# A change to a kernel

A Trainium2 kernel in raw Bass. Each change is traced through the code before it is run; then its result is given, and at the end why.

## The inputs

From the reference program:

~~~python
D_MODEL = 1024
BATCH = 1
SEQ = 1024
DEPTH = 1
DEC_BATCH = 8
DEC_SEQ = 1
PAST_LEN = 2048
PAGE_SIZE = 128
HEAD_DIM = 64
N_HEADS = D_MODEL // HEAD_DIM
N_KV_HEADS = 4
GROUP = N_HEADS // N_KV_HEADS
D_ATTN = N_HEADS * HEAD_DIM
D_KV = N_KV_HEADS * HEAD_DIM
D_RNN = D_MODEL
RNN_BLOCKS = 16
RNN_BLOCK = D_RNN // RNN_BLOCKS
RNN_CONV = 4
RG_C = 8.0
D_FF = ((8 * D_MODEL // 3 + 127) // 128) * 128
FFN_CONV = 3
META_TOKENS = 16
BLOCK = 128
EPS = 1e-6
SB_SCALE = 1.0 / math.sqrt(HEAD_DIM)
SB_BIAS_INIT = -8.0
D_IN = D_ATTN + 2 * D_KV + 2 * D_RNN + 2 * D_MODEL
SPLITS = (D_ATTN, D_ATTN + D_KV, D_ATTN + 2 * D_KV, D_ATTN + 2 * D_KV + D_RNN,
          D_ATTN + 2 * D_KV + 2 * D_RNN)
kernel_name = 'hybrid_stickbreak_rglru_convffn_step'
~~~

The reference program's inputs, by name, type and shape:

~~~text
x_prompt: float32 [1, 1024, 1024]
x_sample: float32 [8, 1, 1024]
cache_k: float32 [1, 160, 128, 4, 64]
cache_v: float32 [1, 160, 128, 4, 64]
page_table: int32 [8, 16]
state_rnn_h: float32 [1, 8, 1024]
state_rnn_conv: float32 [1, 8, 3, 1024]
state_ffn_conv: float32 [1, 8, 2, 5632]
meta_tokens: float32 [16, 1024]
g_mix: float32 [1, 1024]
w_in: float32 [1, 1024, 5632]
sb_bias: float32 [1, 16]
w_rnn_conv: float32 [1, 4, 1024]
b_rnn_conv: float32 [1, 1024]
w_rgate: float32 [1, 16, 64, 64]
b_rgate: float32 [1, 1024]
w_igate: float32 [1, 16, 64, 64]
b_igate: float32 [1, 1024]
rglru_lambda: float32 [1, 1024]
w_out: float32 [1, 1024, 1024]
g_ffn: float32 [1, 1024]
w_up: float32 [1, 1024, 5632]
w_ffn_conv: float32 [1, 3, 5632]
b_ffn_conv: float32 [1, 5632]
w_down: float32 [1, 2816, 1024]
g_final: float32 [1024]
~~~

## The kernel

This version passes the check below. Parts that the changes do not touch are left out, as marked.

~~~python
import concourse.bass as bass
from concourse import mybir
from contextlib import ExitStack
F32, F32R, BF16, I32 = mybir.dt.float32, mybir.dt.float32r, mybir.dt.bfloat16, mybir.dt.int32
ALU, ACT = mybir.AluOpType, mybir.ActivationFunctionType
P = 128
D = 1024
KT = D // P
SEQ, META, DEC = 1024, 16, 8
HD, HEADS, KVH = 64, 16, 4
PROMPT = META + SEQ
FIRST = DEC
LAST = DEC + PROMPT
COLS = 1050
CHUNKS = 3
CW = COLS // CHUNKS
TILES = 9
HEAD_ROWS = DEC + META
K_COL, V_COL, XR_COL, GR_COL, GA_COL, GB_COL = 1024, 1280, 1536, 2560, 3584, 4608
DFF = 2816
FT = DFF // P
EPS = 1e-6
PAGES, PAGE, N_PHYS = 16, 128, 160
R_CONVSTATE, R_H0, R_CONVW, R_CONVB, R_BR, R_BI, R_LAM, R_GMIX, R_GFFN, N_ROWS = 0, 24, 32, 36, 37, 38, 39, 40, 41, 42
F_STATE, F_W, F_B, F_ROWS = 0, 16, 19, 20
def token_tile(t):
    return (0, HEAD_ROWS) if t == 0 else (HEAD_ROWS + P * (t - 1), P)
def tiles_for_chunk(c):
    return next(t + 1 for t in range(TILES) if t == TILES - 1 or sum(token_tile(t)) >= CW * (c + 1))
def nth(turn, per_turn, index, credit=0):
    return turn * per_turn + (index + 1 + credit)
class Chain:
    def __init__(self, eng, sem):
        self.eng, self.sem, self.base, self.n = eng, sem, 0, 0
    def turn(self, base, i, per_turn):
        self.base, self.n = base + i * per_turn, 0
    def mark(self, ins):
        ins.then_inc(self.sem, 1)
        self.n += 1
    def step(self, ins):
        self.mark(ins)
        self.eng.wait_ge(self.sem, self.base + self.n)
def project(pe, out, w_hi, w_lo, x_hi, x_lo, col):
    return project_part(pe, out, w_hi, w_lo, x_hi, x_lo, col, 0, KT)
def project_part(pe, out, w_hi, w_lo, x_hi, x_lo, col, k0, k1):
    last = None
    for k in range(k0, k1):
        for w, x in ((w_hi, x_hi), (w_hi, x_lo), (w_lo, x_hi)):
            last = pe.matmul(out, w[:, k, :], x[:, k, col:col + CW],
                             start=(k == 0 and w is w_hi and x is x_hi), stop=(k == KT - 1 and w is w_lo))
    return last
def phase_qkv(nc, g, sem):
    ctx = ExitStack()
    with ctx:
        sb = lambda name, shape, dt=F32: ctx.enter_context(nc.sbuf_tensor(name, shape, dt))
        pb = lambda name, shape: ctx.enter_context(nc.psum_tensor(name, shape, F32))
# ... lines 57 to 106 left out
        with nc.Block() as block:
            @block.sync
            def _(sp):
                def load_w(slot, index, col):
                    sp.wait_ge(w_lo_ready, index)
                    sp.dma_start(w_raw[:, slot, :, :], w_view[:, :, bass.ds(col, P)]).then_inc(w_in[slot], 16)
                sp.sem_inc(q_stored[0], 32)
                sp.sem_inc(q_stored[1], 32)
                for r, n, src in ((R_CONVSTATE, 24, g.state_rnn_conv.rearrange("o s j d -> (o s j) d")),
                                  (R_H0, 8, g.state_rnn_h[0]), (R_CONVW, 4, g.w_rnn_conv[0]),
# ... lines 117 to 134 left out
                with sp.Fori(0, KT // 2, 1) as i:
                    for s in range(2):
                        load_w(s, nth(i, 2, s) + 2, i * (2 * P) + (2 + s) * P)
                        sp.wait_ge(q_cols, nth(i, 2, s))
                        for h in range(2):
                            sp.dma_start(g.q_scr[bass.ds(i * 4 + 2 * s + h, 1), 0:HD, :].rearrange("a p c -> p (a c)"),
                                         q_stage[HD * h:HD * (h + 1), s, FIRST:LAST]).then_inc(q_stored[s], 16)
                for n in (10, 11):
                    load_w(n % 2, n + 1, P * n)
                for j in range(2):
                    sp.wait_ge(proj_out, 2 + CHUNKS * (KT + j + 1))
                    for h in range(2):
                        sp.dma_start(g.k_scr[2 * j + h, :, :],
                                     kv_ch[HD * h:HD * (h + 1), j, FIRST:LAST]).then_inc(k_stored, 16)
                for t in range(TILES):
                    sp.wait_ge(kv_out, t + 1)
# ... lines 151 to 172 left out
            def _(pool):
                pool.sem_inc(w_lo_ready, 2)
                pool.memset(g.ident[:, :], 0.0).then_inc(consts, 1)
                pool.memset(g.tri[:, :], 1.0).then_inc(consts, 1)
# ... lines 177 to 188 left out
                def low_part(slot, index):
                    pool.wait_ge(w_hi_ready, index)
                    pool.tensor_tensor(w_lo[:, slot, :, :], w_raw[:, slot, :, :],
                                       w_hi[:, slot, :, :].bitcast(F32), ALU.subtract).then_inc(w_lo_ready, 1)
# ... lines 193 to 196 left out
            def _(act):
                own = Chain(act, act_step)
                act.sem_inc(proj_out, 2)
                def square(t):
                    _, nr = token_tile(t)
                    act.wait_ge(x_in[t], 32 if t == 0 else 16)
                    if t >= 2:
                        act.wait_ge(squared, t - 1)
                    act.activation(junk[0:nr, t % 2, :], x_tok[0:nr, t, :], ACT.Square,
                                   accum_out=stat[0:nr, 0, t:t + 1]).then_inc(squared, 1)
                def high_part(slot, chunks, turn):
                    act.wait_ge(w_in[slot], turn)
                    act.wait_ge(proj_done, chunks)
                    act.activation(w_hi[:, slot, :, :], w_raw[:, slot, :, :], ACT.Copy).then_inc(w_hi_ready, 1)
# ... lines 211 to 225 left out
                def evacuate(bank, index, out, scale):
                    act.wait_ge(proj_done, index + 6)
                    act.activation(out, proj[:, bank, 0:CW], ACT.Copy, scale=scale).then_inc(proj_out, 1)
# ... lines 229 to 306 left out
            def _(pe):
                pe.sem_inc(proj_done, 6)
                pe.wait_ge(consts, 3)
                pe.wait_ge(rows_in, 16 * 9)
# ... lines 311 to 325 left out
                def tile(slot, index, first_chunk, base):
                    pe.wait_ge(w_lo_ready, index + 2)
                    for c in range(CHUNKS):
                        n = first_chunk + c
                        pe.wait_ge(proj_out, base + n + 1)
                        last = project(pe, proj[:, n % 2, 0:CW], w_hi[:, slot], w_lo[:, slot],
                                       g.n_hi, g.n_lo, CW * c)
                        last.then_inc(proj_done, 1)
# ... lines 334 to 345 left out
BLOCK_ORDER = (8, 0, 7, 1, 6, 2, 5, 3, 4)
UNITS = tuple((a, b) for a in range(2) for b in BLOCK_ORDER)
SLOTS = len(UNITS)
Z_AT = (0, 1040, 1056, 0, 144, 928, 1200, 0, 400, 928, 0, 16, 928, 1072, 0, 272, 1040, 1440)
Z_RING = 1968
Z_BANK_AT = {0: 1040, 1: 1024, 2: 1024, 3: 1024}
LAG = 2
SUMS_RING = 2096
def unit(s):
    a, b = UNITS[s]
    return (a, b, 0, META, META) if b == 0 else (a, b, META + P * (b - 1), P, META + P * b)
def key_groups(b):
    blocks = [(m, META + P * (m - 1), P) for m in range(1, b + 1)] + [(0, 0, META)]
    return [blocks[n:n + 4] for n in range(0, len(blocks), 4)]
GROUPS_TO = [0]
for _, _b in UNITS:
    GROUPS_TO.append(GROUPS_TO[-1] + len(key_groups(_b)))
GROUPS = GROUPS_TO[-1]
CHUNK_ORDER = [(w, c) for w in ("xr", "ga", "gr") for c in range(CHUNKS)] + \
    [("rg", 0), ("gb", 0), ("ig", 0), ("rg", 1), ("gb", 1), ("ig", 1), ("rg", 2), ("gb", 2), ("ig", 2)]
STEPS_EARLY = (8, 8, 6, 6, 6, 6, 6, 6, 6, 6, 4, 4)
PLACES = []
# ... lines 368 to 377 left out
def chunks_of(s):
    return [n for place in PLACES[s] for n, _, k1 in place if k1 == KT]
def keys_of(s):
    return unit(s)[4] if 0 <= s < SLOTS else 0
def soft_at(s):
    return 0 if s % 2 == 0 else SUMS_RING - keys_of(s)
def pos_at(s):
    at = keys_of(s) if s % 2 == 0 else keys_of(s + 1)
    assert at + keys_of(s) <= (SUMS_RING - keys_of(s + 1) if s % 2 == 0 else soft_at(s))
    return at
def score_banks(s):
    at = Z_BANK_AT.get(unit(s)[1], 0)
    return set(range(at // 512, (at + keys_of(s) - 1) // 512 + 1))
def phase_mix(nc, g, sem):
    ctx = ExitStack()
    with ctx:
        sb = lambda name, shape, dt=F32: ctx.enter_context(nc.sbuf_tensor(name, shape, dt))
        pb = lambda name, shape: ctx.enter_context(nc.psum_tensor(name, shape, F32))
# ... lines 396 to 405 left out
        w_t = sb("b_w_t", [P, 2, 4, P])
        xr = sb("b_xr", [P, COLS])
        xc = sb("b_xc", [P, COLS])
        gr = sb("b_gr", [P, COLS])
# ... lines 410 to 426 left out
        p_av = pb("b_p_av", [P, 512])
        p_kt = pb("b_p_kt", [P, 512])
        p_zd = p_av[:, 256:512].rearrange("p (h n) -> p h n", n=PAGES)
        p_td = p_kt[:, 0:256].rearrange("p (h n) -> p h n", n=PAGES)
        p_vd = p_kt[:, 0:16].rearrange("p (a h) -> p a h", a=2)
        w_in = [sem(f"b_w_in{s}") for s in range(2)]
        q_arr = [sem(f"b_q_arr{s}") for s in range(2)]
        k_arr, v_arr, gw_arr = sem("b_k_arr"), sem("b_v_arr"), sem("b_gw_arr")
        page_arr = [sem(f"b_page_arr{s}") for s in range(2)]
        page_used = sem("b_page_used")
        inits = sem("b_inits")
        w_hi_ready = sem("b_w_hi_ready")
        w_lo_ready = sem("b_w_lo_ready")
        proj_done = sem("b_proj_done")
        proj_out = sem("b_proj_out")
        qk_done = sem("b_qk_done")
        z_copied = sem("b_z_copied")
        pos_done = sem("b_pos_done")
        soft_done = sem("b_soft_done")
        summed = sem("b_summed")
        arg_ready = sem("b_arg_ready")
        w_ready = sem("b_w_ready")
        wt_turned = sem("b_wt_turned")
        wt_out = sem("b_wt_out")
        av_group = sem("b_av_group")
        av_out = sem("b_av_out")
        kt_out = sem("b_kt_out")
        zd_done = sem("b_zd_done")
        zd_read = sem("b_zd_read")
        posd_done = sem("b_posd_done")
        softd_done = sem("b_softd_done")
        laterd_done = sem("b_laterd_done")
        td_done = sem("b_td_done")
        argd_ready = sem("b_argd_ready")
        wd_ready = sem("b_wd_ready")
        vd_added = sem("b_vd_added")
        att_out = sem("b_att_out")
        xc_ready = sem("b_xc_ready")
        tail_done = sem("b_tail_done")
        tail_act = sem("b_tail_act")
        act_step = sem("b_act_step")
        dve_step = sem("b_dve_step")
        gated = sem("b_gated")
        root_used = sem("b_root_used")
        masks = sem("b_masks")
        passed = sem("b_passed")
        w_view = g.w_in.rearrange("o (k p) c -> p (o k) c", p=P)
        T_GR, T_GA, T_GB, T_R, T_I, T_Y, T_SQRT, T_LN, T_A, T_RS, TAIL = range(11)
        with nc.Block() as block:
            @block.sync
            def _(sp):
                def load_w(slot, index, col):
                    sp.wait_ge(w_lo_ready, index)
                    sp.dma_start(w_raw[:, slot, :, :], w_view[:, :, bass.ds(col, P)]).then_inc(w_in[slot], 16)
                def load_pages(i, j):
                    cache = g.cache_k if j < 8 else g.cache_v
                    numbers = [sp.value_load(g.table[0:1, bass.ds(i * PAGES + (2 * (j % 8) + n), 1)],
                                             min_val=0, max_val=N_PHYS - 1) for n in range(2)]
                    sp.wait_ge(page_used, nth(i, 16, j))
                    for n in range(2):
                        src = cache[0].rearrange("n t h d -> n t (h d)")[bass.ds(numbers[n], 1), :, :]
                        sp.dma_start(page[:, j % 2, n, :], src.rearrange("a t c -> (a t) c"))\
                          .then_inc(page_arr[j % 2], 16)
                def load_q(i, a):
                    sp.wait_ge(qk_done, nth(i, SLOTS, 9 * a + 8))
                    sp.dma_start(q_in[:, a, :], g.q_scr[bass.ds(i * 2 + a, 1), :, :]
                                 .rearrange("a p c -> p (a c)")).then_inc(q_arr[a], 16)
                load_w(0, 1, XR_COL)
                sp.wait_ge(inits, 7)
                with sp.Fori(0, KT, 1) as i:
                    group = i // 2
                    load_q(i, 0)
                    load_pages(i, 0)
                    load_q(i, 1)
                    sp.dma_start(k_in[0:HD, :], g.k_scr[bass.ds(group, 1), :, :]
                                 .rearrange("a p c -> p (a c)")).then_inc(k_arr, 16)
                    load_w(1, nth(i, 4, 1), i * P + GA_COL)
                    sp.wait_ge(av_group, nth(i, GROUPS, GROUPS - 1))
                    sp.dma_start(v_in[0:META, 0, :], g.v_scr[0:META, bass.ds(group * HD, HD)]).then_inc(v_arr, 16)
                    sp.dma_start(v_in[:, 1:TILES, :], g.v_scr[META:PROMPT, bass.ds(group * HD, HD)]
                                 .rearrange("(t p) d -> p t d", p=P)).then_inc(v_arr, 16)
                    load_pages(i, 1)
                    sp.wait_ge(proj_done, nth(i, SLOTS, SLOTS - 1))
                    for n, w in ((0, g.w_rgate), (1, g.w_igate)):
                        for h in range(2):
                            sp.dma_start(gate_w[HD * h:HD * (h + 1), n, HD * h:HD * (h + 1)],
                                         w[0, bass.ds(i * 2 + h, 1), :, :].rearrange("a p c -> p (a c)"))\
                              .then_inc(gw_arr, 16)
                    load_w(0, nth(i, 4, 2), i * P + GR_COL)
                    for j in range(2, 16):
                        load_pages(i, j)
# ... lines 518 to 522 left out
            def _(pool):
                pool.sem_inc(w_lo_ready, 2)
                for n, (part, value) in enumerate(((z[:, 0:P], 0.0), (gate_w[:, :, :], 0.0), (k_in[HD:HD + 1, :], 1.0),
                                                   (xc[:, LAST:COLS], 0.0), (zd[:, :, :], 0.0),
# ... lines 527 to 532 left out
                def low_part(slot, index):
                    pool.wait_ge(w_hi_ready, index)
                    pool.tensor_tensor(w_lo[:, slot, :, :], w_raw[:, slot, :, :],
                                       w_hi[:, slot, :, :].bitcast(F32), ALU.subtract).then_inc(w_lo_ready, 1)
# ... lines 537 to 541 left out
            def _(act):
                own = Chain(act, act_step)
                act.sem_inc(proj_out, 2)
                def high_part(slot, chunks, turns):
                    act.wait_ge(w_in[slot], turns)
                    act.wait_ge(proj_done, chunks)
                    act.activation(w_hi[:, slot, :, :], w_raw[:, slot, :, :], ACT.Copy).then_inc(w_hi_ready, 1)
                def tail_step(i, out, in_, func, after=None, **kw):
                    if after is not None:
                        act.wait_ge(tail_act, nth(i, TAIL, after))
                    act.activation(out, in_, func, **kw).then_inc(tail_act, 1)
                def gates(i):
                    ga = g.mix[:, bass.ds(i + 1, 1), :].rearrange("p a c -> p (a c)")
                    act.wait_ge(proj_out, nth(i, SLOTS, SLOTS - 2, 2))
                    tail_step(i, gr[:, :], gr[:, :], ACT.Gelu_apprx_tanh)
                    tail_step(i, ga, ga, ACT.Tanh, scale=0.5)
                    tail_step(i, gb[:, :], gb[:, :], ACT.Tanh, scale=0.5)
                    tail_step(i, rg[:, :], rg[:, :], ACT.Tanh, bias=rc[:, 2:3], scale=0.5)
                def tail(i):
                    act.wait_ge(proj_out, nth(i, SLOTS, SLOTS - 1, 2))
                    tail_step(i, ig[:, :], ig[:, :], ACT.Tanh, bias=rc[:, 3:4], scale=0.5)
                    act.wait_ge(gated, nth(i, 1, 0))
                    tail_step(i, gr[:, :], rg[:, :], ACT.Tanh, T_R, bias=rc[:, 1:2], scale=rc[:, 1:2])
                    tail_step(i, xr[:, :], gr[:, :], ACT.Sqrt, T_Y, scale=2.0)
                    act.preload_act_table_set("natural_log_exp_and_others")
                    tail_step(i, gr[:, :], gr[:, :], ACT.Ln, T_SQRT, bias=1.0)
                def late_tail(i, s):
                    if s == 0:
                        tail_step(i, rg[:, :], rg[:, :], ACT.Exp, bias=rc[:, 0:1], scale=rc[:, 0:1])
                    if s == 1:
                        tail_step(i, gr[:, :], gr[:, :], ACT.Exp, T_LN, scale=-0.5)
# ... lines 573 to 577 left out
                def slots(i, first):
                    own.turn(0, i, 2 * SLOTS + 2)
                    for s in range(SLOTS + LAG):
# ... lines 581 to 599 left out
                        for n in chunks_of(s):
# ... lines 601 to 604 left out
                            else:
                                out = {"xr": xr, "gr": gr, "gb": gb, "rg": rg, "ig": ig}[what][:, cols]
                            if n == 0 and not first:
                                act.wait_ge(root_used, nth(i, 1, 0) - 1)
                            if n == 6 and not first:
                                act.wait_ge(tail_done, nth(i, 1, 0) - 1)
                            act.wait_ge(proj_done, nth(i, SLOTS, n, SLOTS))
                            act.activation(out, p_proj[:, n % 2, 0:CW], ACT.Copy).then_inc(proj_out, 1)
                        if not first:
                            late_tail(i - 1, s)
                        if s == 8:
                            act.wait_ge(zd_read, nth(i, 1, 0))
                            own.step(act.activation(softd[:, :, :], zd[:, :, :], ACT.Abs))
                            own.step(act.activation(softd[:, :, :], softd[:, :, :], ACT.Exp, scale=-1.0))
                            act.activation(softd[:, :, :], softd[:, :, :], ACT.Ln, bias=1.0).then_inc(softd_done, 1)
                        if s == 11:
                            act.wait_ge(argd_ready, nth(i, 1, 0))
                            act.activation(zd[:, :, :], zd[:, :, :], ACT.Exp).then_inc(wd_ready, 1)
                    assert own.n == 2 * SLOTS + 2
                    tail(i)
                slots(0, True)
                with act.Fori(1, KT, 1) as i:
                    slots(i, False)
                for s in range(2):
                    late_tail(KT - 1, s)
            @block.vector
            def _(dve):
                own = Chain(dve, dve_step)
                for s, n in ((z_copied, 2), (summed, 2), (arg_ready, 1), (wt_out, 1), (av_out, 1),
                             (vd_added, 1)):
                    dve.sem_inc(s, n)
                dve.wait_ge(inits, 7)
                dve.wait_ge(masks, 2)
                def turn_out(i, s, n):
                    a, b, q0, nq, nk = unit(s)
                    q = GROUPS_TO[s] + n
                    blocks = key_groups(b)[n]
                    full = [m for m, _, size in blocks if size == P]
                    dve.wait_ge(wt_turned, nth(i, GROUPS, q, GROUPS))
                    dve.wait_ge(av_group, nth(i, GROUPS, q - 2, GROUPS))
                    if full and len(blocks) > len(full):
                        dve.tensor_copy(w_t[:, q % 2, 0:len(full), 0:nq], p_wt[:, 0:len(full), 0:nq])
                    if len(blocks) > len(full):
                        r = len(full)
                        dve.tensor_copy(w_t[0:META, q % 2, r, 0:nq], p_wt[0:META, r, 0:nq]).then_inc(wt_out, 1)
                    else:
                        dve.tensor_copy(w_t[:, q % 2, 0:len(full), 0:nq], p_wt[:, 0:len(full), 0:nq])\
                           .then_inc(wt_out, 1)
                def values_out(i, s):
                    a, b, q0, nq, nk = unit(s)
                    dve.wait_ge(av_group, nth(i, GROUPS, GROUPS_TO[s + 1] - 1, GROUPS))
                    rows = slice(HD * a, HD * (a + 1))
                    dve.tensor_copy(g.mix[rows, bass.ds(i, 1), FIRST + q0:FIRST + q0 + nq]
                                    .rearrange("p a c -> p (a c)"),
                                    p_av[rows, P * (s % 2):P * (s % 2) + nq]).then_inc(av_out, 1)
                def conv(i, s):
                    cw = lambda j: pc[:, R_CONVW + j:R_CONVW + j + 1]
                    cb = pc[:, R_CONVB:R_CONVB + 1]
                    if s == 4:
                        own.mark(dve.tensor_copy(pc[:, :], g.par[:, bass.ds(i, 1), :].rearrange("p a r -> p (a r)")))
                        own.mark(dve.tensor_copy(rc[:, :], g.rates[:, :, bass.ds(i, 1)].rearrange("p r a -> p (r a)")))
                        dve.wait_ge(proj_out, nth(i, SLOTS, 2, 2))
                        own.mark(dve.tensor_copy(g.x_out[:, bass.ds(i, 1), 0:DEC].rearrange("p a c -> p (a c)"),
                                                 xr[:, 0:DEC]))
                        own.step(dve.tensor_copy(g.x_out[:, bass.ds(i, 1), DEC:DEC + 3].rearrange("p a c -> p (a c)"),
                                                 xr[:, LAST - 3:LAST]))
                        own.step(dve.tensor_scalar(xc[:, 0:DEC], xr[:, 0:DEC], cw(3), cb, ALU.mult, ALU.add))
                        for j in range(3):
                            own.step(dve.scalar_tensor_tensor(xc[:, 0:DEC], pc[:, R_CONVSTATE + j:R_CONVSTATE + 24:3],
                                                              cw(j), xc[:, 0:DEC], ALU.mult, ALU.add))
                    if s == 5:
                        own.step(dve.memset(xr[:, FIRST - 3:FIRST], 0.0))
                        own.step(dve.tensor_scalar(xc[:, FIRST:LAST], xr[:, FIRST:LAST], cw(3), cb,
                                                   ALU.mult, ALU.add))
                    if s in (7, 8, 10):
                        j = {7: 2, 8: 1, 10: 0}[s]
                        ins = dve.scalar_tensor_tensor(xc[:, FIRST:LAST], xr[:, FIRST - 3 + j:LAST - 3 + j], cw(j),
                                                       xc[:, FIRST:LAST], ALU.mult, ALU.add)
                        if j:
                            own.step(ins)
                        else:
                            ins.then_inc(xc_ready, 1)
                CONV_STEPS = 8 + 2 + 2
                def decode(i, s):
                    if s < 8:
                        dve.wait_ge(page_used, nth(i, 16, s, 2))
                        if s:
                            dve.wait_ge(zd_done, nth(i, 8, s - 1))
                        dve.tensor_copy(k_t[:, :, :].rearrange("p a c -> p (a c)"), p_kt[:, :]).then_inc(kt_out, 1)
                    if s == 8:
                        dve.wait_ge(zd_done, nth(i, 8, 7))
                        dve.tensor_tensor(zd[:, :, :], p_zd,
                                          g.bias_all[:, :].unsqueeze(2).to_broadcast([P, HEADS, PAGES]),
                                          ALU.add).then_inc(zd_read, 1)
                        dve.wait_ge(zd_read, nth(i, 1, 0))
                        dve.tensor_scalar(posd[:, :, :], zd[:, :, :], 0.0, None, ALU.max).then_inc(posd_done, 1)
                        dve.wait_ge(posd_done, nth(i, 2, 0))
                    if s == 9:
                        dve.wait_ge(softd_done, nth(i, 1, 0))
                        dve.tensor_tensor(spd[:, :, 0:PAGES], softd[:, :, :], posd[:, :, :],
                                          ALU.add).then_inc(posd_done, 1)
                        dve.wait_ge(posd_done, nth(i, 2, 1))
                        flat = lambda x: x[:, :, :].rearrange("p h n -> p (h n)")
                        n = HEADS * (PAGES + 1)
                        dve.tensor_tensor_scan(flat(laterd)[:, 0:n - 1][:, ::-1],
                                               flat(g.page_mask)[:, 0:n - 1][:, ::-1],
                                               flat(spd)[:, 1:n][:, ::-1], 0.0,
                                               ALU.mult, ALU.add).then_inc(laterd_done, 1)
                    if s == 10:
                        dve.wait_ge(td_done, nth(i, 1, 0))
                        dve.tensor_tensor(zd[:, :, :], zd[:, :, :], p_td, ALU.subtract).then_inc(argd_ready, 1)
                    if s >= 12:
                        dve.wait_ge(page_used, nth(i, 16, s - 4, 2))
                        if s == 12:
                            dve.tensor_copy(vacc[:, :, :], p_vd).then_inc(vd_added, 1)
                        else:
                            dve.tensor_tensor(vacc[:, :, :], vacc[:, :, :], p_vd, ALU.add).then_inc(vd_added, 1)
                        dve.wait_ge(vd_added, nth(i, 8, s - 12, 1))
                def decode_values_out(i):
                    for pair in range(2):
                        for half in range(2):
                            for odd in range(2):
                                t0 = 4 * pair + 2 * half
                                last = dve.tensor_copy(g.att_dec[HD * odd:HD * (odd + 1), t0:t0 + 2, bass.ds(i, 1)],
                                                vacc[HD * half:HD * (half + 1), pair,
                                                     4 * half + odd:4 * half + odd + 3:2].unsqueeze(2))
                    last.then_inc(att_out, 1)
                    dve.wait_ge(att_out, nth(i, 1, 0))
                def tail(i):
                    dve.wait_ge(tail_act, nth(i, TAIL, T_GB))
                    dve.scalar_tensor_tensor(gb[:, :], gb[:, :], 1.0, gr[:, :], ALU.add, ALU.mult).then_inc(gated, 1)
                def late_tail(i, s):
                    here = g.mix[:, bass.ds(i, 1), :].rearrange("p a c -> p (a c)")
                    ga = g.mix[:, bass.ds(i + 1, 1), :].rearrange("p a c -> p (a c)")
                    if s == 0:
                        dve.wait_ge(tail_act, nth(i, TAIL, T_I))
                        own.step(dve.scalar_tensor_tensor(ig[:, :], ig[:, :], 1.0, xc[:, :], ALU.add, ALU.mult))
                        dve.wait_ge(tail_act, nth(i, TAIL, T_SQRT))
                        dve.scalar_tensor_tensor(ig[:, :], ig[:, :], 0.5, xr[:, :], ALU.mult, ALU.mult)\
                           .then_inc(root_used, 1)
                        dve.wait_ge(av_out, nth(i, SLOTS, SLOTS - 1, 1))
                        own.mark(dve.tensor_scalar(g.gate_dec[:, bass.ds(i, 1), :].rearrange("p a c -> p (a c)"),
                                                   ga[:, 0:DEC], 1.0, None, ALU.add))
                    if s == 1:
                        own.mark(dve.scalar_tensor_tensor(here[:, FIRST:LAST], ga[:, FIRST:LAST], 1.0,
                                                          here[:, FIRST:LAST], ALU.add, ALU.mult))
                        dve.wait_ge(root_used, nth(i, 1, 0))
                        dve.wait_ge(tail_act, nth(i, TAIL, T_RS))
                        own.step(dve.tensor_tensor(ig[:, :], ig[:, :], gr[:, :], ALU.mult))
                    if s == 3:
                        own.mark(dve.tensor_tensor_scan(ig[:, FIRST:LAST], rg[:, FIRST:LAST], ig[:, FIRST:LAST], 0.0,
                                                        ALU.mult, ALU.add))
                        own.step(dve.tensor_tensor(rg[:, 0:DEC], rg[:, 0:DEC], pc[:, R_H0:R_H0 + DEC], ALU.mult))
                        own.step(dve.tensor_tensor(ig[:, 0:DEC], ig[:, 0:DEC], rg[:, 0:DEC], ALU.add))
                        own.mark(dve.tensor_copy(g.h_out[:, bass.ds(i, 1), 0:DEC].rearrange("p a c -> p (a c)"),
                                                 ig[:, 0:DEC]))
                        own.step(dve.tensor_copy(g.h_out[:, bass.ds(i, 1), DEC:DEC + 1].rearrange("p a c -> p (a c)"),
# ... lines 762 to 765 left out
                    if s == 5:
                        dve.tensor_tensor(here[:, FIRST:LAST], gb[:, FIRST:LAST], here[:, FIRST:LAST],
                                          ALU.add).then_inc(tail_done, 1)
                TAIL_STEPS, LATE_STEPS = 0, 11
# ... lines 770 to 816 left out
                slots(0, True)
                with dve.Fori(1, KT, 1) as i:
                    slots(i, False)
                own.turn(KT * (CONV_STEPS + TAIL_STEPS + LATE_STEPS) - LATE_STEPS, 0, 0)
                for s in (0, 1, 3, 4, 5):
                    late_tail(KT - 1, s)
                dve.wait_ge(tail_done, KT)
                own.step(dve.tensor_tensor(g.gate_dec[:, :, :], g.gate_dec[:, :, :], g.att_dec[:, :, :],
                                           ALU.mult))
                own.step(dve.tensor_tensor(g.mix[:, 0:KT, 0:DEC], g.mix[:, 0:KT, 0:DEC], g.gate_dec[:, :, :],
                                           ALU.add))
            @block.tensor
            def _(pe):
                for s, n in ((proj_done, SLOTS), (qk_done, SLOTS), (wt_turned, GROUPS), (av_group, GROUPS),
                             (page_used, 2)):
                    pe.sem_inc(s, n)
                pe.wait_ge(masks, 2)
                def scores(i, s):
                    a, b, q0, nq, nk = unit(s)
                    zp = Z_BANK_AT.get(b, 0)
                    if s == 0:
                        pe.wait_ge(k_arr, 16 * nth(i, 1, 0))
                    if s % 9 == 0:
                        pe.wait_ge(q_arr[a], 16 * nth(i, 1, 0))
                    alone = s == 0 or score_banks(s) & score_banks(s - 1)
                    pe.wait_ge(z_copied, nth(i, SLOTS, s + 1 if alone else s))
                    diagonal = zp + nk - nq
                    c = zp
                    while c < zp + nk:
                        e = min(zp + nk, (c // 512 + 1) * 512)
                        m = max(c, diagonal)
                        last = pe.matmul(p_z[0:nq, c:e], q_in[:, a, q0:q0 + nq], k_in[:, c - zp:e - zp],
                                         start=True, stop=m >= e)
                        if m < e:
                            last = pe.matmul(p_z[0:nq, m:e], ident_b[0:nq, 0:nq],
                                             never[0:nq, m - diagonal:e - diagonal], start=False, stop=True)
                        c = e
                    last.then_inc(qk_done, 1)
                def turn(i, s, n):
                    a, b, q0, nq, nk = unit(s)
                    q = GROUPS_TO[s] + n
                    if n == 0:
                        pe.wait_ge(w_ready, nth(i, SLOTS, s))
                    pe.wait_ge(wt_out, nth(i, GROUPS, q))
                    if b == 0:
                        pe.sem_inc(passed, 1)
                    for r, (m, k0, size) in enumerate(key_groups(b)[n]):
                        last = pe.transpose(p_wt[0:size, r, 0:nq], z[0:nq, Z_AT[s] + k0:Z_AT[s] + k0 + size],
                                            g.ident[0:nq, 0:nq])
                    last.then_inc(wt_turned, 1)
                def values(i, s, n):
                    a, b, q0, nq, nk = unit(s)
                    q = GROUPS_TO[s] + n
                    groups = key_groups(b)
                    if s == 0 and n == 0:
                        pe.wait_ge(v_arr, 32 * nth(i, 1, 0))
                    if n == 0:
                        pe.wait_ge(av_out, nth(i, SLOTS, s))
                    if n == 0 and s == 9 - LAG:
                        pe.wait_ge(zd_read, nth(i, 1, 0))
                    pe.wait_ge(wt_out, nth(i, GROUPS, q, 1))
                    for r, (m, k0, size) in enumerate(groups[n]):
                        last = pe.matmul(p_av[HD * a:HD * (a + 1), P * (s % 2):P * (s % 2) + nq],
                                         v_in[0:size, m, :], w_t[0:size, q % 2, r, 0:nq],
                                         start=(n == 0 and r == 0), stop=(m == 0))
                    last.then_inc(av_group, 1)
                def decode(i, s):
                    if 1 <= s <= 8:
                        j = s - 1
                        pe.wait_ge(kt_out, nth(i, 8, j))
                        if s > LAG:
                            pe.wait_ge(av_out, nth(i, SLOTS, s - LAG))
                        for n in range(2):
                            for pair in range(2):
                                last = pe.matmul(p_zd[:, 8 * pair:8 * (pair + 1), 2 * j + n], k_t[:, 2 * n + pair, :],
                                                 g.q_block[:, pair, bass.ds(i, 1), :].rearrange("p a h -> p (a h)"),
                                                 start=True, stop=True)
                        last.then_inc(zd_done, 1)
                    if s < 8:
                        pe.wait_ge(page_arr[s % 2], 32 * nth(i, 8, s // 2))
                        if s == 0:
                            pe.wait_ge(vd_added, nth(i, 8, -1, 1))
                        for n in range(2):
                            for pair in range(2):
                                r = 2 * n + pair
                                last = pe.transpose(p_kt[:, P * r:P * (r + 1)],
                                                    page[:, s % 2, n, P * pair:P * (pair + 1)], g.ident[:, :])
                        last.then_inc(page_used, 1)
                    if s == 10:
                        pe.wait_ge(laterd_done, nth(i, 1, 0))
                        pe.matmul(p_td, g.tri[:, :], spd[:, :, 0:PAGES], start=True, stop=False)
# ... lines 908 to 922 left out
                def project_piece(i, n, k0, k1):
# ... lines 924 to 932 left out
                    else:
                        tile = ("xr", "ga", "gr", "gb").index(what)
                        if k0 == 0 and c == 0:
                            pe.wait_ge(w_lo_ready, nth(i, 4, tile, 2))
# ... lines 937 to 959 left out
def phase_out(nc, g, sem):
    ctx = ExitStack()
    with ctx:
        sb = lambda name, shape, dt=F32: ctx.enter_context(nc.sbuf_tensor(name, shape, dt))
        pb = lambda name, shape: ctx.enter_context(nc.psum_tensor(name, shape, F32))
# ... lines 965 to 984 left out
        def rows_of(t):
            return g.x1_scr[0:HEAD_ROWS, :] if t == 0 else g.x1_scr[HEAD_ROWS + P * (t - 1):HEAD_ROWS + P * t, :]
# ... lines 987 to 989 left out
                def load_x(t):
                    if t >= 2:
                        sp.wait_ge(stored[t % 2], 16 * (t // 2))
                        sp.wait_ge(normed, t - 1)
                    if t == 0:
                        sp.dma_start(x1[0:DEC, 0, :], g.x_sample.rearrange("s o d -> (s o) d")).then_inc(x_arr[0], 16)
                        sp.dma_start(x1[DEC:HEAD_ROWS, 0, :], g.meta_tokens).then_inc(x_arr[0], 16)
                    else:
                        sp.dma_start(x1[:, t % 2, :], g.x_prompt[0, P * (t - 1):P * t, :]).then_inc(x_arr[t % 2], 16)
# ... lines 999 to 1014 left out
            def _(pool):
                for k in range(KT):
                    pool.wait_ge(wo_hi_ready, k + 1)
                    pool.tensor_tensor(wo_lo[:, k, :], wo_raw[:, k % 2, :], wo_hi[:, k, :].bitcast(F32),
                                       ALU.subtract).then_inc(wo_lo_ready, 1)
# ... lines 1020 to 1094 left out
FPAIR = 2
TURNS = FT // FPAIR
UPC = 2 * FPAIR * CHUNKS
DOWNC = KT * CHUNKS
def phase_ffn(nc, g, sem):
    ctx = ExitStack()
    with ctx:
        sb = lambda name, shape, dt=F32: ctx.enter_context(nc.sbuf_tensor(name, shape, dt))
        pb = lambda name, shape: ctx.enter_context(nc.psum_tensor(name, shape, F32))
# ... lines 1104 to 1137 left out
        def up_col(i, u):
            return i * (FPAIR * P) + (P * (u // 2) + (DFF if u % 2 else 0))
        with nc.Block() as block:
            @block.sync
            def _(sp):
                def load_up(slot, index, i, u):
                    sp.wait_ge(lo_ready, index)
                    sp.dma_start(w_raw[:, slot, :, :], up_view[:, :, bass.ds(up_col(i, u), P)]).then_inc(w_arr[slot], 16)
                def load_down(slot, index, i, n):
                    sp.wait_ge(lo_ready, index)
                    sp.dma_start(w_raw[:, slot, :, :].rearrange("p k c -> p (k c)"),
                                 g.w_down[0, bass.ds(i * (FPAIR * P) + P * n, P), :]).then_inc(w_arr[slot], 16)
# ... lines 1150 to 1168 left out
            def _(pool):
                pool.sem_inc(lo_ready, 2)
                pool.memset(y[:, 0:KT, :], 0.0).then_inc(inits, 1)
                def low_up(slot, index, raw):
                    pool.wait_ge(hi_up, index)
                    pool.tensor_tensor(w_lo[:, slot, :, :], w_raw[:, raw, :, :],
                                       w_hi[:, slot, :, :].bitcast(F32), ALU.subtract).then_inc(lo_ready, 1)
                def low_down(n, index, raw):
                    pool.wait_ge(hi_down, index)
                    pool.tensor_tensor(wd_lo[:, n, :], w_raw[:, raw, :, :].rearrange("p k c -> p (k c)"),
                                       wd_hi[:, n, :].bitcast(F32), ALU.subtract).then_inc(lo_ready, 1)
# ... lines 1180 to 1190 left out
            def _(act):
                act.sem_inc(up_out, 2)
                def high_up(slot, chunks, raw, turns):
                    act.wait_ge(w_arr[raw], turns)
                    act.wait_ge(up_done, chunks)
                    act.activation(w_hi[:, slot, :, :], w_raw[:, raw, :, :], ACT.Copy).then_inc(hi_up, 1)
                def high_down(n, chunks, raw, turns):
                    act.wait_ge(w_arr[raw], turns)
                    act.wait_ge(down_done, chunks)
                    act.activation(wd_hi[:, n, :], w_raw[:, raw, :, :].rearrange("p k c -> p (k c)"),
                                   ACT.Copy).then_inc(hi_down, 1)
                def up_tile(i, u):
                    act.wait_ge(conv_done, nth(i, 4, u))
                    for c in range(CHUNKS):
                        n = CHUNKS * u + c
                        act.wait_ge(up_done, nth(i, UPC, n, 6))
                        act.activation(up[:, u % 2, CW * c:CW * (c + 1)], p_up[:, n % 2, 0:CW],
                                       ACT.Copy).then_inc(up_out, 1)
                def gelu(i, n):
                    act.wait_ge(conv_done, nth(i, 4, 2 * n, 2))
                    act.activation(cv[:, 0, 0:LAST], cv[:, 0, 0:LAST], ACT.Gelu_apprx_tanh).then_inc(gelu_done, 1)
                def high_a(i):
                    for n in range(FPAIR):
                        act.wait_ge(prod_done, nth(i, FPAIR, n))
                        act.activation(a_hi[:, n, 0:LAST], prod[:, n, 0:LAST], ACT.Copy).then_inc(a_hi_ready, 1)
# ... lines 1216 to 1249 left out
            def _(dve):
                own = Chain(dve, dve_step)
                for s, n in ((conv_done, 2), (down_out, 4), (prod_done, 2)):
                    dve.sem_inc(s, n)
                CONV = 7
                def conv(i, u):
# ... lines 1256 to 1266 left out
                    for j in range(2):
                        own.step(dve.scalar_tensor_tensor(c[:, 0:DEC], fp[:, F_STATE + j:F_STATE + 16:2], cw(j),
                                                          c[:, 0:DEC], ALU.mult, ALU.add))
                    own.step(dve.memset(x[:, FIRST - 2:FIRST], 0.0))
                    own.step(dve.tensor_scalar(c[:, FIRST:LAST], x[:, FIRST:LAST], cw(2), cb, ALU.mult, ALU.add))
                    own.step(dve.scalar_tensor_tensor(c[:, FIRST:LAST], x[:, FIRST - 1:LAST - 1], cw(1),
                                                      c[:, FIRST:LAST], ALU.mult, ALU.add))
                    dve.scalar_tensor_tensor(c[:, FIRST:LAST], x[:, FIRST - 2:LAST - 2], cw(0),
                                             c[:, FIRST:LAST], ALU.mult, ALU.add).then_inc(conv_done, 1)
                def gated(i, n):
                    dve.wait_ge(gelu_done, nth(i, FPAIR, n))
                    dve.wait_ge(conv_done, nth(i, 4, 2 * n + 1, 2))
                    dve.tensor_tensor(prod[:, n, 0:LAST], cv[:, 0, 0:LAST], cv[:, 1, 0:LAST],
                                      ALU.mult).then_inc(prod_done, 1)
                    dve.wait_ge(prod_done, nth(i, FPAIR, n, 2))
                def low_a(m):
                    for n in range(FPAIR):
                        dve.wait_ge(a_hi_ready, nth(m, FPAIR, n))
                        dve.tensor_tensor(a_lo[:, n, 0:LAST], prod[:, n, 0:LAST], a_hi[:, n, 0:LAST].bitcast(F32),
                                          ALU.subtract).then_inc(a_lo_ready, 1)
                    dve.wait_ge(a_lo_ready, nth(m, FPAIR, 1, 1))
                def add_down(m):
                    for n in range(DOWNC):
                        tile, c = n // CHUNKS, n % CHUNKS
                        to = y[:, tile, CW * c:CW * (c + 1)]
                        dve.wait_ge(down_done, nth(m, DOWNC, n, DOWNC))
                        dve.tensor_tensor(to, to, p_down[:, n % 4, 0:CW], ALU.add).then_inc(down_out, 1)
# ... lines 1294 to 1317 left out
            def _(pe):
                for s, n in ((up_done, 6), (down_done, DOWNC)):
                    pe.sem_inc(s, n)
                pe.wait_ge(par_arr, 16 * 18)
                for half in range(2):
# ... lines 1323 to 1328 left out
                def up_tiles(i, split):
                    for u in range(4):
                        pe.wait_ge(lo_ready, split(u))
                        for c in range(CHUNKS):
                            n = CHUNKS * u + c
                            pe.wait_ge(up_out, nth(i, UPC, n))
                            project(pe, p_up[:, n % 2, 0:CW], w_hi[:, u % 2], w_lo[:, u % 2],
                                    g.n_hi, g.n_lo, CW * c).then_inc(up_done, 1)
# ... lines 1337 to 1354 left out
def phase_last(nc, g, sem):
    ctx = ExitStack()
    with ctx:
        sb = lambda name, shape, dt=F32: ctx.enter_context(nc.sbuf_tensor(name, shape, dt))
        pb = lambda name, shape: ctx.enter_context(nc.psum_tensor(name, shape, F32))
# ... lines 1360 to 1404 left out
                def rows(n):
                    src, t, to = kept[n]
                    act.wait_ge(rows_turned, n + 1)
                    act.activation(to[:, P * t:P * (t + 4)], p_rows[0:to.shape[0], n % 4, :],
                                   ACT.Copy).then_inc(rows_out, 1)
# ... lines 1410 to 1462 left out
    def __init__(self, ins, outs):
        (self.x_prompt, self.x_sample, self.cache_k, self.cache_v, self.page_table, self.state_rnn_h,
         self.state_rnn_conv, self.state_ffn_conv, self.meta_tokens, self.g_mix, self.w_in, self.sb_bias,
         self.w_rnn_conv, self.b_rnn_conv, self.w_rgate, self.b_rgate, self.w_igate, self.b_igate,
         self.rglru_lambda, self.w_out, self.g_ffn, self.w_up, self.w_ffn_conv, self.b_ffn_conv,
         self.w_down, self.g_final) = (ins[name] for name in _INS)
        (self.y_prompt, self.y_sample, self.prompt_k, self.prompt_v, self.prompt_rnn_h, self.prompt_rnn_conv,
         self.prompt_ffn_conv, self.sample_k, self.sample_v, self.sample_rnn_h, self.sample_rnn_conv,
         self.sample_ffn_conv) = (outs[name] for name, _ in _OUTS)
def hybrid_step(nc, a, o):
    ctx = ExitStack()
    with ctx:
        sb = lambda name, shape, dt=F32: ctx.enter_context(nc.sbuf_tensor(name, shape, dt))
        sem = lambda name: ctx.enter_context(nc.semaphore(name))
# ... lines 1477 to 1494 left out
        g.q_scr = nc.dram_tensor("q_scr", (HEADS, HD + 1, PROMPT), F32).ap()
        g.k_scr = nc.dram_tensor("k_scr", (KVH, HD, PROMPT), F32).ap()
        g.x1_scr = nc.dram_tensor("x1_scr", (HEAD_ROWS + SEQ, D), F32).ap()
        g.v_scr = nc.dram_tensor("v_scr", (PROMPT, KVH * HD), F32).ap()
# ... lines 1499 to 1504 left out
_INS = ['x_prompt', 'x_sample', 'cache_k', 'cache_v', 'page_table', 'state_rnn_h', 'state_rnn_conv',
# ... lines 1506 to 1508 left out
_OUTS = [('y_prompt', (1, SEQ, D)), ('y_sample', (DEC, 1, D)),
# ... lines 1510 to 1514 left out
def kernel(**inputs):
# ... lines 1516 to 1520 left out
    for name in _INS:
        x = np.ascontiguousarray(inputs[name])
        arrays[f"in_{name}"] = x
        ins[name] = nc.dram_tensor(f"in_{name}", x.shape, mybir.dt.from_np(x.dtype), kind="ExternalInput").ap()
    for name, shape in _OUTS:
        outs[name] = nc.dram_tensor(f"out_{name}", shape, F32, kind="ExternalOutput").ap()
# ... lines 1527 to 1530 left out
~~~

## The check

Each version is built for the chip and then run in the instruction-level simulator with its race detector on. The run must end, and the outputs must be finite and agree with the reference within bounds. A version can fail by a data race, a semaphore race, a deadlock, NaN or inf, wrong values, a read of memory that it has not written, or a refusal by the build. The simulator fills memory that was never written with NaN and refuses most reads of bytes that still belong to an earlier tile.

## Change 1, to the kernel above

~~~diff
--- before.py
+++ after.py
@@ -469,7 +469,7 @@
         gated = sem("b_gated")
         root_used = sem("b_root_used")
         masks = sem("b_masks")
-        passed = sem("b_passed")
+        passed = [sem(f"b_passed{s}") for s in range(2)]
         w_view = g.w_in.rearrange("o (k p) c -> p (o k) c", p=P)
         T_GR, T_GA, T_GB, T_R, T_I, T_Y, T_SQRT, T_LN, T_A, T_RS, TAIL = range(11)
         with nc.Block() as block:
@@ -653,6 +653,8 @@
                 def values_out(i, s):
                     a, b, q0, nq, nk = unit(s)
                     dve.wait_ge(av_group, nth(i, GROUPS, GROUPS_TO[s + 1] - 1, GROUPS))
+                    if b == 0:
+                        dve.sem_inc(passed[1], 1)
                     rows = slice(HD * a, HD * (a + 1))
                     dve.tensor_copy(g.mix[rows, bass.ds(i, 1), FIRST + q0:FIRST + q0 + nq]
                                     .rearrange("p a c -> p (a c)"),
@@ -664,6 +666,7 @@
                         own.mark(dve.tensor_copy(pc[:, :], g.par[:, bass.ds(i, 1), :].rearrange("p a r -> p (a r)")))
                         own.mark(dve.tensor_copy(rc[:, :], g.rates[:, :, bass.ds(i, 1)].rearrange("p r a -> p (r a)")))
                         dve.wait_ge(proj_out, nth(i, SLOTS, 2, 2))
+                        own.mark(dve.memset(xr[:, FIRST - 3:FIRST], 0.0))
                         own.mark(dve.tensor_copy(g.x_out[:, bass.ds(i, 1), 0:DEC].rearrange("p a c -> p (a c)"),
                                                  xr[:, 0:DEC]))
                         own.step(dve.tensor_copy(g.x_out[:, bass.ds(i, 1), DEC:DEC + 3].rearrange("p a c -> p (a c)"),
@@ -673,7 +676,6 @@
                             own.step(dve.scalar_tensor_tensor(xc[:, 0:DEC], pc[:, R_CONVSTATE + j:R_CONVSTATE + 24:3],
                                                               cw(j), xc[:, 0:DEC], ALU.mult, ALU.add))
                     if s == 5:
-                        own.step(dve.memset(xr[:, FIRST - 3:FIRST], 0.0))
                         own.step(dve.tensor_scalar(xc[:, FIRST:LAST], xr[:, FIRST:LAST], cw(3), cb,
                                                    ALU.mult, ALU.add))
                     if s in (7, 8, 10):
@@ -859,7 +861,7 @@
                         pe.wait_ge(w_ready, nth(i, SLOTS, s))
                     pe.wait_ge(wt_out, nth(i, GROUPS, q))
                     if b == 0:
-                        pe.sem_inc(passed, 1)
+                        pe.sem_inc(passed[0], 1)
                     for r, (m, k0, size) in enumerate(key_groups(b)[n]):
                         last = pe.transpose(p_wt[0:size, r, 0:nq], z[0:nq, Z_AT[s] + k0:Z_AT[s] + k0 + size],
                                             g.ident[0:nq, 0:nq])
~~~

### Trace

1. The hunks, in order:
- `passed` becomes a list of two semaphores, `b_passed0` and `b_passed1`.
- `values_out` gains `dve.sem_inc(passed[1], 1)` when b == 0.
- `conv` at s == 4 gains `own.mark(dve.memset(xr[:, FIRST - 3:FIRST], 0.0))` right after the `proj_out` wait.
- `conv` at s == 5 loses the same memset, which was an `own.step`.
- `turn` on the tensor queue now increments `passed[0]`.

2. Do the semaphores carry any order? Printed lines only increment `passed`; none waits on it. BLOCK_ORDER holds block 0 once, so UNITS has two units with b == 0, s = 1 and s = 10. Key group 0 of block 0 is one group, so PE adds 2 per turn, 16 over KT = 8 turns. `values_out`, if called once per unit, adds 2 per turn to the other semaphore. Each semaphore has a single incrementing engine, and no printed wait can be met by either. The names are distinct, and one more semaphore is small growth; the full total sits partly in left-out lines. `sem_inc` in `values_out` follows the `av_group` wait and touches no memory. This closes.

3. Does moving the memset upset the Chain counts? Before, s == 4 had marks for pc, rc and the first x_out copy (3), a step for the second x_out copy, a step for `tensor_scalar`, and three steps in the loop: 8. At s == 5 there were 2, and s = 7 and 8 give one each. `CONV_STEPS = 8 + 2 + 2` is 12. After, s == 4 has 9, s == 5 has 1, and 7 and 8 have 2: again 12. `own.turn` bases in the left-out `slots` depend on that total, which is unchanged. `mark` adds to n, so the next `step` waits for everything including the memset. No deadlock comes from the counts.

4. Is the memset ordered after the writer of xr? ScalarE copies the projection chunks into xr and increments `proj_out`; `dve.wait_ge(proj_out, nth(i, SLOTS, 2, 2))` covers chunk n = 2, so i*18 + 5, i.e. 2 initial plus three chunks. The memset stands behind that wait, so the write-after-write against ScalarE is closed by it.

5. Which bytes does it touch, and who reads them next? FIRST = DEC = 8, so the memset writes columns 5, 6, 7. The next vector instruction is `dve.tensor_copy(g.x_out[...0:DEC], xr[:, 0:DEC])`, which reads columns 0 to 7. They overlap in 5..7. The memset is only `own.mark`ed: it increments `dve_step` but no `wait_ge` follows. The first wait is inside the `own.step` of the second copy, after the first copy has been issued.

6. Does the queue order close that? The Trainium skill, on the Vector engine, states that the DRAIN does not make a same-engine read-after-write safe, and that a semaphore between the two removes the stale read (stale tails were measured). The code treats pairs the same way: `zd_read`, `posd_done`, `vd_added` are each waited on by the vector queue itself before its next dependent read. So memset and copy are an unordered write and read of xr[:, 5:8], in turn i = 0 and in all eight turns. The finding stands as a data race.

7. What would the values be if the memset always landed first? Columns 0..7 of xr are the eight decode samples. x_out columns 5..7 would be zero, and `tensor_scalar(xc[:, 0:DEC], xr[:, 0:DEC], cw(3), cb, ...)`, now after the step's wait, surely reads zeros for samples 5, 6, 7. In the old placement both reads finished before the memset. So the decode convolution of three samples is wrong on every schedule: a second fault, finite and wrong.

8. Other readers of the moved write: the second x_out copy reads `xr[:, LAST - 3:LAST]`, columns 1045..1047, disjoint. At s == 5 `tensor_scalar` reads xr from column 8; at s = 7, 8, 10 the shifted reads begin at columns 7, 6, 5, and want zeros there, which the s == 4 step's wait has delivered. The memset itself is a plain F32 SBUF write, legal for VectorE.

9. Weighing: the unordered pair in step 5 is met in the first turn at s == 4, on every schedule, while the run is under the race detector. The wrong samples of step 7 are equally certain but show only when outputs are compared at the end. The forecast is a data race on xr[:, 5:8], with wrong values behind it should the detector accept queue order.

Verdict before the run: it fails with a data race (chance of passing: 2 in 100).

### Result

The version failed with a data race.

~~~text
RaceCondition: Single-core race (core 0)
READ(b_xr) without proper synchronization with prior op WRITE(b_xr) which is DVE instruction #134, but this READ is only synchronized with DVE instructions through #128.
Prior Instruction I-2450 : DVE Memset wait:S[b_proj_out]>=5 out=[dt.float32@b_xr_set+5:[[1050, 128], [1, 3]]] mode=Const constant=0  update:S[b_dve_step]++1
Current Instruction I-2451 : DVE TensorCopy out=[dt.float32@x_out_set:[[88, 128], [1, 8]]] in=[dt.float32@b_xr_set:[[1050, 128], [1, 8]]]  update:S[b_dve_step]++1
~~~

## Trying a fix

Steps 5 and 6 found it: I-2450 is the marked memset of `b_xr` at offset 5, three columns; I-2451 reads eight columns, synchronized only through #128, not #134. Step 7's wrong samples rule out a mere wait: the memset must follow both reads of xr[:, 0:DEC].

~~~diff
--- before.py
+++ after.py
@@ -667,5 +667,4 @@
                         own.mark(dve.tensor_copy(rc[:, :], g.rates[:, :, bass.ds(i, 1)].rearrange("p r a -> p (r a)")))
                         dve.wait_ge(proj_out, nth(i, SLOTS, 2, 2))
-                        own.mark(dve.memset(xr[:, FIRST - 3:FIRST], 0.0))
                         own.mark(dve.tensor_copy(g.x_out[:, bass.ds(i, 1), 0:DEC].rearrange("p a c -> p (a c)"),
                                                  xr[:, 0:DEC]))
@@ -673,4 +672,5 @@
                                                  xr[:, LAST - 3:LAST]))
                         own.step(dve.tensor_scalar(xc[:, 0:DEC], xr[:, 0:DEC], cw(3), cb, ALU.mult, ALU.add))
+                        own.mark(dve.memset(xr[:, FIRST - 3:FIRST], 0.0))
                         for j in range(3):
                             own.step(dve.scalar_tensor_tensor(xc[:, 0:DEC], pc[:, R_CONVSTATE + j:R_CONVSTATE + 24:3],
~~~

Both reads of the decode columns are waited on before the memset issues, so their values survive. The three loop steps touch only pc and xc, and their waits cover the mark before s == 5. Slot 4 still adds 9 counts and slot 5 adds 1, so CONV_STEPS stays 12. The remaining risk is small: a left-out reader of xr or the total of semaphores with the second passed entry. Chance of passing: 95 in 100.

The patched version passed the check.

The pass bears out the order of reads first, memset second, and that 9 counts in slot 4 with 1 in slot 5 fit the chain. The patched version was not run on a chip. The patch cures the fault and keeps both the move to `s == 4` and the two `passed` semaphores; the memset only stands later within that slot. The run also settles the forecast's doubt about left-out readers and the semaphore total, for this check.

## Why change 1 failed

The deciding rule comes from the Trainium skill's Vector engine page: the DRAIN does not make a same-engine read after a write safe, so the pair needs a wait or an explicit drain. Before the change, the `own.step` waits at `s == 4` finished both reads of the decode columns, and the memset at `s == 5` had its own wait before the next read.

A chip would be harmed: the later `tensor_scalar` of the decode columns stands behind the step's wait and reads zeros in columns 5 to 7. That follows from the code; no run showed the wrong values.

The trace in hindsight. The forecast before the first run was right. Step 5 decided it by setting the overlap against a `mark` without a wait, and step 6 supplied the rule. Step 3's recount holds, 12 before and 12 after, though it leaned on `own.turn` bases in the left-out `slots`. The pass of the patched version, which keeps both `passed` semaphores, settles step 2's doubt about them for this check. The second fault, of step 7, was never run by itself; in the patched version it is absent, since both reads finish before the memset.

To carry over. When a memset of a padding strip moves earlier on the Vector queue, list every read of those columns that it now precedes: check both that the old data is no longer needed and that a wait or an explicit drain, not just an increment, stands before the next overlapping read.
